# A change to a kernel

A Trainium2 kernel in Tile. Each change is traced through the code before it is run; then its result is given, and at the end why.

## The inputs

From the reference program:

~~~python
D_MODEL = 2048
BATCH = 1
SEQ = 512
DEPTH = 1
ATTN_WIDTH = D_MODEL // 2
HEAD_DIM_ATTN = 128
N_HEADS_ATTN = ATTN_WIDTH // HEAD_DIM_ATTN
DILATION_PATTERNS = ((128, 1), (512, 4), (2048, 16))
RET_WIDTH = D_MODEL // 2
N_HEADS_RET = 4
RET_V_DIM = RET_WIDTH // N_HEADS_RET
RET_QK_DIM = RET_V_DIM // 2
RET_CHUNK = 128
MIX_WIDTH = ATTN_WIDTH + RET_WIDTH
IN_SPLIT_SIZES = (ATTN_WIDTH, ATTN_WIDTH, ATTN_WIDTH, ATTN_WIDTH,
                  N_HEADS_RET * RET_QK_DIM, N_HEADS_RET * RET_QK_DIM, RET_WIDTH, RET_WIDTH)
IN_PROJ_WIDTH = sum(IN_SPLIT_SIZES)
IN_SPLIT_IDX = tuple(int(i) for i in np.cumsum(IN_SPLIT_SIZES)[:-1])
NORM_EPS = 1e-6
MASK_VALUE = -1e30
kernel_name = "hybrid_dilated_attn_retention_encoder"
_drawn_inputs = setup_inputs
def setup_inputs(seed: int = 0) -> dict:
    key = jax.random.key(seed)
    ks = jax.random.split(key, 10)
    f32 = jnp.float32
    x = jax.random.normal(ks[0], (BATCH, SEQ, D_MODEL), f32)
    c = jax.random.normal(ks[1], (BATCH, D_MODEL), f32)
    norm_gain = 1.0 + 0.02 * jax.random.normal(ks[2], (DEPTH, D_MODEL), f32)
    w_ada = 0.5 * D_MODEL ** -0.5 * jax.random.normal(ks[3], (DEPTH, D_MODEL, 3 * D_MODEL), f32)
    b_ada = 0.02 * jax.random.normal(ks[4], (DEPTH, 3 * D_MODEL), f32)
    w_in = D_MODEL ** -0.5 * jax.random.normal(ks[5], (DEPTH, D_MODEL, IN_PROJ_WIDTH), f32)
    w_out = MIX_WIDTH ** -0.5 * jax.random.normal(ks[6], (DEPTH, MIX_WIDTH, D_MODEL), f32)
    gamma = 1.0 - jnp.exp2(-5.0 - jnp.arange(N_HEADS_RET, dtype=f32))
    base_logit = jnp.log(gamma) - jnp.log1p(-gamma)
    ret_decay_logit_f = base_logit[None] + 0.1 * jax.random.normal(ks[7], (DEPTH, N_HEADS_RET), f32)
    ret_decay_logit_b = base_logit[None] + 0.1 * jax.random.normal(ks[8], (DEPTH, N_HEADS_RET), f32)
    final_gain = 1.0 + 0.02 * jax.random.normal(ks[9], (D_MODEL,), f32)
    return {"x": x, "c": c, "norm_gain": norm_gain, "w_ada": w_ada, "b_ada": b_ada,
            "w_in": w_in, "w_out": w_out, "ret_decay_logit_f": ret_decay_logit_f,
            "ret_decay_logit_b": ret_decay_logit_b, "final_gain": final_gain}
def setup_inputs(seed=0):
    import zlib
    import numpy as np
    out = dict(_drawn_inputs(seed))
    spreads = {}
    factors = {'norm_gain': 8.0, 'b_ada': 3.662, 'final_gain': 2.789}
    for name, (base, spread) in spreads.items():
        noise = np.random.default_rng([zlib.crc32(name.encode()), seed]).standard_normal(out[name].shape)
        drawn = base * np.exp(spread * noise) if base else spread * noise
        out[name] = __import__('jax').numpy.asarray(drawn.astype(out[name].dtype))
    for name, factor in factors.items():
        out[name] = (out[name] * factor).astype(out[name].dtype)
    return out
~~~

## The kernel

This version passes the check below. Parts that the changes do not touch are left out, as marked.

~~~python
import math
from contextlib import ExitStack
import concourse.bass as bass
import concourse.tile as tile
from concourse import mybir
from concourse.masks import make_identity
from concourse._compat import with_exitstack
F32 = mybir.dt.float32
F32R = mybir.dt.float32r
I32 = mybir.dt.int32
AF = mybir.ActivationFunctionType
ALU = mybir.AluOpType
AX = mybir.AxisListType
PSUM = bass.MemoryType.PSUM
P = 128
D = 2048
S = 512
NT = S // P
NK = D // P
HD = 128
N_HEADS_A = 8
RET_V = 256
EPS = 1e-6
SLOPES = [2.0 ** (-8.0 * (h + 1.0) / N_HEADS_A) for h in range(N_HEADS_A)]
SCALE = HD ** -0.5
MASK = -1e30
TW = 2 * S - P
OFF = S - P
OFF_QA, OFF_KA, OFF_VA, OFF_ZA = 0, 1024, 2048, 3072
OFF_QR, OFF_KR, OFF_VR, OFF_ZR = 4096, 4608, 5120, 6144
UC = 256
CHUNKS = [1, 2, 2, 3, 4, 4]
N_PERSIST = 2
MORE_AT, MORE = 2, 5
ADA_SPAN = 0.65
TAB_SPAN = 16
WARM = 4, 1, 1
FIRST_W = OFF_KA + UC
LAG = 3
RAW, RAW1, WB, LOOK, LEAD, LEAD0, LEAD1, EB, YB = 3, 3, 3, 2, 4, 2, 8, 1, 22
LINE = 16
GR = 2
GATE_RATE = 0.9
N_FIRST = 13
AR = 3
@with_exitstack
def trunk_kernel(ctx, tc, x, c, norm_gain, w_ada, b_ada, w_in, w_out, dec_f, dec_b, final_gain, out):
    nc = tc.nc
    x2, o2 = x[0], out[0]
    wi, wo, wa = w_in[0], w_out[0], w_ada[0]
    const = ctx.enter_context(tc.tile_pool(name="const", bufs=1))
    wp = ctx.enter_context(tc.tile_pool(name="wp", bufs=2))
    psP = ctx.enter_context(tc.tile_pool(name="psP", bufs=4, space=PSUM))
    psA = ctx.enter_context(tc.tile_pool(name="psA", bufs=3, space=PSUM))
    psM = ctx.enter_context(tc.tile_pool(name="psM", bufs=1, space=PSUM))
    small = ctx.enter_context(tc.tile_pool(name="small", bufs=8))
    def bank(pool, nm):
        return pool.tile([P, 512], F32, tag="b", name=nm)
    turn = [0]
    def bank4(nm):
        turn[0] += 1
        return bank(psA if turn[0] % 4 else psM, nm)
    def f32(ap):
        return ap.bitcast(F32)
    early = {"on": True, "n": 0, "lead": LEAD0}
    def raw_tile():
        early["n"] += 1
        if early["on"] and early["n"] % 2 == 0:
            return aap.tile([P, 1024], F32, tag="raw1", name="raw1", bufs=RAW1)
        return wp.tile([P, 1024], F32, tag="raw", name="raw", bufs=RAW)
    def rsqrt_mean(dst, ss, inv_n, n):
        ms = small.tile([P, 4], F32, tag="ms", name="ms")
        nc.vector.tensor_scalar(ms[:, :n], ss, inv_n, EPS, op0=ALU.mult, op1=ALU.add)
        nc.gpsimd.tensor_tensor(dst, ms[:, :n], mhalf[:, :n], op=ALU.pow)
    def mm3(o, lh, ll, rh, rl, start, stop, swap=False):
        nc.tensor.matmul(o, lh, rh, start=start, stop=False, skip_group_check=True)
        for a, b in ((ll, rh), (lh, rl)) if swap else ((lh, rl), (ll, rh)):
            nc.tensor.matmul(o, a, b, start=False, stop=stop and b is (rl if swap else rh), skip_group_check=True)
    hp_scope = ExitStack()
    hp = hp_scope.enter_context(tc.tile_pool(name="hp", bufs=1, side="right"))
    hh = [hp.tile([P, S], F32R, name=f"hh{k}") for k in range(NK)]
    groups = [range(sum(CHUNKS[:i]), sum(CHUNKS[: i + 1])) for i in range(len(CHUNKS))]
    xt_tiles = {i: hp.tile([P, len(g), S], F32, tag=f"g{i}", name=f"xT{i}") for i, g in enumerate(groups) if i}
    xT = {k: xt_tiles[i][:, k - groups[i][0], :] for i in xt_tiles for k in groups[i]}
    hl = [None] * NK
    xn_scope = ExitStack()
    aap = xn_scope.enter_context(tc.tile_pool(name="aap", bufs=2, side="right"))
    x3_scope = ExitStack()
    x3p = x3_scope.enter_context(tc.tile_pool(name="x3p", bufs=1, side="right"))
    x_scope = ExitStack()
    xp = x_scope.enter_context(tc.tile_pool(name="xp", bufs=1, side="right"))
    c_row = xp.tile([NK, P], F32, name="c_row")
    bg_row = xp.tile([48, P], F32, name="bg_row")
    raw0 = [xp.tile([P, NK, P], F32, name=f"raw0{b}") for b in range(2)]
    xn = [(x3p if t == 3 else xp).tile([P, D], F32, name=f"xt{t}") for t in range(NT)]
    def load0(q, b, i):
        q.dma_start(
            raw0[b][:, i * 8 : (i + 1) * 8],
            wa[i * 8 * P : (i + 1) * 8 * P, b * D : b * D + P].rearrange("(a p) f -> p a f", p=P),
        )
    nc.gpsimd.dma_start(c_row, c.rearrange("b (k p) -> (b k) p", p=P))
    for q, t, a, b in ((nc.scalar, 0, 0, 1024), (nc.sync, 0, 1024, D), (nc.scalar, 1, 0, D), (nc.scalar, 2, 0, D)):
        q.dma_start(xn[t][:, a:b], x2[t * P : (t + 1) * P, a:b])
    for i in range(2):
        for b in range(2):
            load0(nc.sync, b, i)
    nc.sync.dma_start(xn[3], x2[3 * P : S, :])
    raw_w = raw_tile()
    nc.sync.dma_start(raw_w[:, : 2 * UC], wi[0:P, FIRST_W : FIRST_W + 2 * UC])
    ssx = const.tile([P, NT, 2], F32, name="ssx")
    rsx = const.tile([P, NT], F32, name="rsx")
    ident = const.tile([P, P], F32, name="ident")
    make_identity(nc, ident)
    ones = const.tile([P, P], F32, name="ones")
    nc.gpsimd.memset(ones, 1.0)
    ones_r = const.tile([P, 1], F32R, name="ones_r")
    mhalf = const.tile([P, 4], F32, name="mhalf")
    nc.gpsimd.memset(mhalf, -0.5)
    mln2 = const.tile([P, 1], F32, name="mln2")
    nc.gpsimd.memset(mln2, -math.log(2.0))
    nc.gpsimd.dma_start(bg_row[0:32, :], b_ada[:, 0 : 2 * D].rearrange("b (k p) -> (b k) p", p=P))
    nc.gpsimd.dma_start(bg_row[32:48, :], norm_gain.rearrange("b (k p) -> (b k) p", p=P))
    ct = const.tile([P, NK], F32, name="ct")
    ce = const.tile([P, NK], F32, name="ce")
    av = const.tile([P, NK], F32, name="av")
    sv = const.tile([P, NK], F32, name="sv")
    md = const.tile([P, 2 * NK], F32, name="md")
    pin = tc.keep_in_program_order
    marks = {}
    def after(ins, ref):
        tc.add_manual_dep(
            ins.ins,
            ref.ins.name,
            mybir.DependencyInfo(mybir.DependencyClass.NoSync, mybir.DependencyReason.DATA),
            reason="after",
        )
    def conv(src, n, at, pin_low=None):
        both = wp.tile([P, 1024 + 128], F32R, tag="w", name="w", bufs=WB)
        hi, lo = both[:, at : at + 512], both[:, at + 512 : at + 1024]
        dh, dl = hi[:, :n], lo[:, :n]
        if len(src.shape) == 3:
            dh = dh.rearrange("p (k f) -> p k f", k=src.shape[1])
            dl = dl.rearrange("p (k f) -> p k f", k=src.shape[1])
        c1 = nc.scalar.copy(dh, src)
        if pin_low is not None:
            pin_low.append(lambda: pin(nc.vector.tensor_tensor(dl, src, f32(dh), op=ALU.subtract)))
            pin(c1)
            return hi, lo
        c2 = nc.vector.tensor_tensor(dl, src, f32(dh), op=ALU.subtract)
        marks["split"] = c2
        marks["conv"] = marks.get("conv", 0) + 1
        if marks["conv"] < 3:
            after(c1, marks["hh"])
            after(c2, marks["hl"])
        return hi, lo
    def make_h(k, nk, k_first):
        tmp = aap.tile([P, S], F32, tag="ht", name="ht", bufs=4)
        a, b = av[:, k : k + 1], sv[:, k : k + 1]
        ins = nc.scalar.activation(hh[k], xT[k], AF.Identity, scale=a, bias=b)
        if k_first == 1:
            marks["hh"] = ins
            nc.vector.tensor_scalar(tmp, xT[k], a, b, op0=ALU.mult, op1=ALU.add)
        else:
            nc.scalar.activation(tmp, xT[k], AF.Identity, scale=a, bias=b)
        tmps[k] = tmp
    def make_hl(k, nk, k_first):
        if k == k_first:
            i = [g[0] for g in groups].index(k)
            new = hp.tile([P, nk, S], F32R, tag=f"g{i}", name=f"hl{k}")
            for j in range(nk):
                hl[k + j] = new[:, j, :]
        nc.vector.tensor_tensor(hl[k], tmps[k], f32(hh[k]), op=ALU.subtract)
    tmps = {}
    def h_pieces(k0, nk):
        return [(lambda f=f, k=k: f(k, nk, k0)) for f in (make_h, make_hl) for k in range(k0, k0 + nk)]
    def ada_pieces(k0, nk):
        n = nk * P
        acc = aap.tile([P, 2, 4 * P], F32, tag="aacc", name="aacc")
        npc = 2048 // (2 * n)
        raws = {}
        def load(kr):
            raw = aap.tile([P, 2048], F32, tag="araw", name="araw", bufs=AR)
            rv = raw[:, : npc * 2 * n].rearrange("p (a b f) -> p a b f", a=npc, b=2)
            src = wa[kr * P : (kr + npc) * P, 0 : 2 * D].rearrange(
                "(a p) (b f) -> p a b f", p=P, b=2
            )[:, :, :, k0 * P : k0 * P + n]
            for b in range(2):
                nc.sync.dma_start(rv[:, :, b], src[:, :, b])
            raws[kr] = rv
        def add(kr):
            rv = raws[kr]
            for a in range(npc):
                if kr + a == 0:
                    first = nc.scalar.activation(acc[:, :, :n], rv[:, a], AF.Copy, scale=ct[:, 0:1])
                    if k0 in (1, 3):
                        after(first, marks["hh"])
                else:
                    ins = nc.vector.scalar_tensor_tensor(
                        acc[:, :, :n], rv[:, a], ct[:, kr + a : kr + a + 1], acc[:, :, :n],
                        op0=ALU.mult, op1=ALU.add,
                    )
                    if k0 in (1, 3) and kr + a == 1:
                        after(ins, marks["hl"])
        def sums():
            ks = slice(k0, k0 + nk)
            sl = slice(NK + k0, NK + k0 + nk)
            if k0 == 1:
                ps = bank(psM, "psm")
                for b in range(2):
                    for j in range(nk):
                        nc.tensor.matmul(
                            ps[:, b * nk + j : b * nk + j + 1], acc[:, b, j * P : (j + 1) * P], ones[:, 0:1],
                            start=b + j == 0, stop=b + j == nk, skip_group_check=True,
                        )
                nc.vector.tensor_tensor(sv[:, ks], ps[:, 0:nk], bg[:, ks], op=ALU.add)
                nc.vector.tensor_tensor(av[:, ks], ps[:, nk : 2 * nk], bg[:, sl], op=ALU.add)
                marks["hl"] = nc.vector.tensor_tensor(
                    av[:, ks], av[:, ks], bg[:, 32 + k0 : 32 + k0 + nk], op=ALU.mult
                )
                return
            for b in range(2):
                if b == 0 or nk > 2:
                    ps = bank(psM, "psm")
                    o = 0
                for j in range(nk):
                    cs = slice(o + j * P, o + (j + 1) * P)
                    nc.tensor.transpose(ps[:, cs], acc[:, b, j * P : (j + 1) * P], ident)
                for j in range(nk):
                    junk = aap.tile([P, P], F32, tag="junk", name="junk")
                    col = b * NK + k0 + j
                    cs = slice(o + j * P, o + (j + 1) * P)
                    nc.scalar.activation(junk, ps[:, cs], AF.Identity, accum_out=md[:, col : col + 1])
                o += nk * P
            nc.vector.tensor_tensor(sv[:, ks], md[:, ks], bg[:, ks], op=ALU.add)
            nc.vector.tensor_tensor(av[:, ks], md[:, sl], bg[:, sl], op=ALU.add)
            nc.vector.tensor_tensor(av[:, ks], av[:, ks], bg[:, 32 + k0 : 32 + k0 + nk], op=ALU.mult)
        krs = list(range(0, NK, npc))
        def step(i):
            if i >= AR:
                add(krs[i - AR])
            if i < len(krs):
                load(krs[i])
        return (
            [(lambda i=i: step(i)) for i in range(len(krs) + AR)]
            + [sums]
            + h_pieces(k0, nk)
        )
    bg = const.tile([P, 48], F32, name="bg")
    def turn_rows():
        pin(nc.tensor.transpose(ps0[:, 64:112], bg_row, ident[0:48, 0:48]))
    def rows():
        pin(nc.vector.tensor_copy(bg, ps0[:, 64:112]))
        pin(nc.vector.tensor_scalar_add(bg[:, 16:32], bg[:, 16:32], 1.0))
    def silu_c_pe():
        pin(nc.tensor.transpose(ps0[:, 0:NK], c_row, ident[0:NK, 0:NK]))
    def silu_c():
        pin(nc.scalar.activation(ce, ps0[:, 0:NK], AF.Exp, scale=-1.0))
        pin(nc.vector.tensor_scalar_add(ce, ce, 1.0))
        pin(nc.vector.reciprocal(ce, ce))
        pin(nc.vector.tensor_tensor(ct, ps0[:, 0:NK], ce, op=ALU.mult))
    psa = bank(psA, "psa")
    psk = bank(psA, "psk")
    ps0 = bank(psA, "ps0")
    psk3 = bank(psM, "psk3")
    row0 = xp.tile([1, 2 * P], F32, name="row0")
    def sums0(b, i):
        for a in range(8 * i, 8 * i + 8):
            pin(
                nc.tensor.matmul(
                    psa[0:1, b * P : (b + 1) * P], ct[:, a : a + 1], raw0[b][:, a, :],
                    start=a + b == 0, stop=a == NK - 1, skip_group_check=True,
                )
            )
    def sums0_turned():
        pin(nc.scalar.copy(row0, psa[0:1, 0 : 2 * P]))
        for b in range(2):
            pin(nc.tensor.transpose(psa[:, 256 + b : 257 + b], row0[:, b * P : (b + 1) * P], ident[0:1, 0:1]))
    def shift_scale0():
        pin(nc.vector.tensor_tensor(sv[:, 0:1], psa[:, 256:257], bg[:, 0:1], op=ALU.add))
        pin(nc.vector.tensor_tensor(av[:, 0:1], psa[:, 257:258], bg[:, NK : NK + 1], op=ALU.add))
        pin(nc.vector.tensor_tensor(av[:, 0:1], av[:, 0:1], bg[:, 32:33], op=ALU.mult))
    def squares_a(t):
        sa = xp.tile([P, 1024], F32, tag="sqa", name="sqa")
        marks["sq"] = pin(nc.scalar.activation(sa, xn[t][:, 0:1024], AF.Square, accum_out=ssx[:, t, 0:1]))
    def squares(t):
        sd = aap.tile([P, 1024], F32, tag="aacc", name="sqd")
        v = xn[t][:, 1024:2048]
        pin(nc.vector.tensor_tensor_reduce(sd, v, v, 1.0 / D, EPS, ALU.mult, ALU.add, ssx[:, t, 1:2]))
    def factor(t):
        ms = small.tile([P, 1], F32, tag="ms1", name="ms1", bufs=2)
        pin(
            nc.vector.scalar_tensor_tensor(
                ms, ssx[:, t, 0:1], 1.0 / D, ssx[:, t, 1:2], op0=ALU.mult, op1=ALU.add
            )
        )
        nc.gpsimd.tensor_tensor(rsx[:, t : t + 1], ms, mhalf[:, 0:1], op=ALU.pow)
    def scaled(t, a, b):
        v = xn[t][:, a:b]
        marks["sc"] = pin(nc.vector.tensor_scalar_mul(v, v, rsx[:, t : t + 1]))
    psx = {}
    def k0_part(t):
        o = psk3[:, 0:P] if t == 3 else psk[:, t * P : (t + 1) * P]
        pin(nc.tensor.transpose(o, xn[t][:, 0:P], ident))
    BANKS = (1, 5), (5, 8), (8, 12), (12, 16)
    def turned(t, b, late=False):
        ps = psx[t, b] = bank(psM if late else psP, "psx")
        for k in range(*BANKS[b]):
            j = k - BANKS[b][0]
            ins = nc.tensor.transpose(ps[:, j * P : (j + 1) * P], xn[t][:, k * P : (k + 1) * P], ident)
            if not late:
                pin(ins)
    def evacuated(t, b, eng, late=False):
        k0, k1 = BANKS[b]
        for i, g in enumerate(groups):
            lo, hi = max(g[0], k0), min(g[-1] + 1, k1)
            if i and lo < hi:
                dst = xt_tiles[i][:, lo - g[0] : hi - g[0], t * P : (t + 1) * P]
                src = psx[t, b][:, (lo - k0) * P : (hi - k0) * P].rearrange("p (k f) -> p k f", k=hi - lo)
                marks[eng] = eng(dst, src)
                if not late:
                    pin(marks[eng])
    act, dve = nc.scalar.copy, nc.vector.tensor_copy
    hl[0] = hp.tile([P, 1, S], F32R, tag="g0", name="hl0")[:, 0, :]
    tmp0 = aap.tile([P, S], F32, tag="ht", name="ht", bufs=4)
    def h0_high(cols, src):
        marks["hh"] = pin(nc.scalar.activation(hh[0][:, cols], src, AF.Identity, scale=av[:, 0:1], bias=sv[:, 0:1]))
    def h0_sum(cols, src):
        pin(nc.vector.tensor_scalar(tmp0[:, cols], src, av[:, 0:1], sv[:, 0:1], op0=ALU.mult, op1=ALU.add))
    def h0_low(cols):
        marks["hl"] = pin(nc.vector.tensor_tensor(hl[0][:, cols], tmp0[:, cols], f32(hh[0][:, cols]), op=ALU.subtract))
    def warm(n, ps):
        for _ in range(n):
            o = ps[:, 128:512].rearrange("p (a f) -> p a f", a=3)
            pin(nc.tensor.matmul(o, ones, ident.unsqueeze(1).to_broadcast([P, 3, P]), start=True, stop=True))
    A, B = slice(0, 3 * P), slice(3 * P, S)
    warm(WARM[0], psk3)
    squares_a(0)
    squares(0)
    factor(0)
    silu_c_pe()
    scaled(0, 0, P)
    scaled(0, P, 1024)
    silu_c()
    warm(WARM[1], psk3)
    k0_part(0)
    turned(0, 0)
    turned(0, 1)
    scaled(0, 1024, D)
    turned(0, 2)
    turned(0, 3)
    evacuated(0, 0, act)
    evacuated(0, 1, act)
    for t in (1, 2):
        squares_a(t)
        squares(t)
        factor(t)
    warm(WARM[2], psk3)
    turn_rows()
    sums0(0, 0)
    evacuated(0, 2, act)
    evacuated(0, 3, act)
    for t in (1, 2):
        scaled(t, 0, P)
        scaled(t, P, 1024)
        k0_part(t)
        turned(t, 0)
        turned(t, 1)
        evacuated(t, 0, act)
        evacuated(t, 1, act)
        sums0(t % 2, t // 2)
    sums0(1, 1)
    scaled(1, 1024, D)
    scaled(2, 1024, D)
    rows()
    squares_a(3)
    squares(3)
    factor(3)
    turned(1, 2)
    sums0_turned()
    pinned = []
    first_w = conv(raw_w[:, : 2 * UC], 2 * UC, LINE, pinned)
    shift_scale0()
# ... lines 383 to 398 left out
    def last_rows(b):
        if b == 1:
            v = xn[3][:, 1024:D]
            after(nc.vector.tensor_scalar_mul(v, v, rsx[:, 3:4]), marks["sc"])
        turned(3, b, True)
        evacuated(3, b, dve if b else act, True)
    late = [lambda b=b: last_rows(b) for b in range(4)]
    x_scope.close()
    dlt = const.tile([P, TW], F32, name="dlt")
    lcn = const.tile([P, TW], F32, name="lcn")
    lg = const.tile([P, 8], F32, name="lg")
    nlg = const.tile([P, 8], F32, name="nlg")
    def table_pieces(scratch):
        V = nc.vector
# ... lines 413 to 415 left out
        def p0():
            nc.gpsimd.iota(ti, pattern=[[1, TW]], base=-OFF, channel_multiplier=-1)
            V.tensor_copy(dlt, ti)
            nc.scalar.activation(lcn, dlt, AF.Abs)
        def p1():
            V.tensor_single_scalar(t2, lcn, 256.0, op=ALU.is_le)
            V.tensor_single_scalar(lcn, lcn, 64.0, op=ALU.is_le)
        def p2():
            V.tensor_single_scalar(ti, ti, 15, op=ALU.bitwise_and)
            V.scalar_tensor_tensor(lcn, ti, 0.0, lcn, op0=ALU.is_equal, op1=ALU.add)
        def p3():
            V.tensor_single_scalar(ti, ti, 3, op=ALU.bitwise_and)
            V.scalar_tensor_tensor(t2, ti, 0.0, t2, op0=ALU.is_equal, op1=ALU.mult)
        def p4():
            V.tensor_tensor(lcn, lcn, t2, op=ALU.add)
            V.tensor_scalar(t2, lcn, 2.0, math.log(2.0), op0=ALU.is_equal, op1=ALU.mult)
        def p5():
            V.tensor_scalar(tf, lcn, 3.0, math.log(3.0), op0=ALU.is_equal, op1=ALU.mult)
            V.tensor_tensor(t2, t2, tf, op=ALU.add)
        def p6():
            V.tensor_scalar(tf, lcn, 0.0, MASK, op0=ALU.is_equal, op1=ALU.mult)
            V.tensor_tensor(lcn, t2, tf, op=ALU.add)
        def p7():
# ... lines 439 to 441 left out
            e8 = small.tile([P, 8], F32, tag="e8", name="e8", bufs=1)
            z8 = small.tile([P, 8], F32, tag="z8", name="z8", bufs=1)
            q8 = small.tile([P, 8], F32, tag="q8", name="q8", bufs=1)
# ... lines 445 to 459 left out
    gap = ctx.enter_context(tc.tile_pool(name="gap", bufs=1))
    gap.tile([P, 24], F32, name="gap")
    yp = ctx.enter_context(tc.tile_pool(name="yp", bufs=YB))
    ytiles = [None] * NK
    def y_new(k):
        ytiles[k] = yp.tile([P, S], F32, tag="y", name=f"y{k}")
        return ytiles[k]
# ... lines 467 to 469 left out
    place = {"T": LINE, "N": 0}
    def shared_conv(ats, c0s, k0, nk):
        m = len(c0s)
        lo_c = min(c0s)
        st = {}
        def ld():
            if k0 == 0 and lo_c == FIRST_W:
                assert m == 2
            elif "raw" not in st:
                raw = raw_tile()
                rv = raw[:, : nk * m * UC].rearrange("p (k f) -> p k f", k=nk)
                nc.sync.dma_start(
                    rv,
                    wi[k0 * P : (k0 + nk) * P, lo_c : lo_c + m * UC].rearrange("(k p) f -> p k f", p=P),
                )
                st["raw"] = rv
        def cv(j):
            off = (c0s[j] - lo_c) // UC
            if nk == 1:
                if k0 == 0 and lo_c == FIRST_W:
                    st[0] = first_w
                if off // 2 not in st:
                    a, b = off // 2 * 512, min(off // 2 * 512 + 512, m * UC)
                    st[off // 2] = conv(st["raw"][:, 0, a:b], b - a, ats[j])
                w = st[off // 2]
                o = off % 2 * UC
                return w[0][:, o : o + UC], w[1][:, o : o + UC]
            return conv(st["raw"][:, :, off * UC : (off + 1) * UC], nk * UC, ats[j])
        return [(ld, lambda j=j: cv(j)) for j in range(m)]
    def run_queue():
        while queue:
            f = queue.pop(0)
            if f is None:
                return
            f()
# ... lines 505 to 520 left out
    def flush_one():
        item, wt = pending.pop(0)
        item["mm"](wt)
        if not hold_queue:
            run_queue()
    def flush():
        while loaded or pending:
            feed(None)
    def unit_items(mode, c0, k0, nk, pss, start, stop, post, cvf=None, leave=False):
        items = []
        hold = {}
        ks = list(range(k0, k0 + nk))
        for a in range(0, nk, 2):
            kk = ks[a : a + 2]
            def ld(a=a):
                m = min(4, nk - a)
                raw = raw_tile()
                nc.sync.dma_start(
                    raw[:, : m * UC].rearrange("p (k f) -> p k f", k=m),
                    wi[(k0 + a) * P : (k0 + a + m) * P, c0 : c0 + UC].rearrange(
                        "(k p) f -> p k f", p=P
                    ),
                )
                hold["raw", a] = raw
            def cv(a=a, kk=kk):
                raw = hold["raw", a // 4 * 4]
                at = 0 if leave and a + 2 >= nk else place[mode]
                return conv(raw[:, (a % 4) * UC : (a % 4 + len(kk)) * UC], len(kk) * UC, at)
            def mm(wt, kk=kk, last=(a + 2 >= nk)):
# ... lines 550 to 554 left out
                if mode == "T":
                    for ft in range(2):
                        fs = slice(ft * P, (ft + 1) * P)
                        for j, k in enumerate(kk):
                            mm3(
                                ps[ft], wh[:, j, fs], wl[:, j, fs], hh[k], hl[k],
                                start and k == k0, stop and k == k0 + nk - 1, k == 0,
                            )
                else:
                    for t in range(NT):
                        o = ps[t // 2][:, (t % 2) * UC : (t % 2 + 1) * UC]
                        ts = slice(t * P, (t + 1) * P)
                        for j, k in enumerate(kk):
                            mm3(
                                o, hh[k][:, ts], hl[k][:, ts], wh[:, j, :], wl[:, j, :],
                                start and k == k0 and t % 2 == 0, stop and k == k0 + nk - 1,
                            )
                if last:
# ... lines 573 to 576 left out
    cur = {}
    def split(hi, lo, src, scale=1.0):
        nc.scalar.activation(hi, src, AF.Copy, scale=scale)
        if scale == 1.0:
            nc.vector.tensor_tensor(lo, src, f32(hi), op=ALU.subtract)
        else:
            nc.vector.scalar_tensor_tensor(lo, src, scale, f32(hi), op0=ALU.mult, op1=ALU.subtract)
    def ev_split(key, scale, g):
        def ev(srcs):
            for i in range(2):
                h = pools["w"].tile([P, 512], F32R, tag=f"{key}h{i}", name=f"{key}h{i}", bufs=1)
                l = pools["w"].tile([P, 512], F32R, tag=f"{key}l{i}", name=f"{key}l{i}", bufs=1)
                split(h, l, srcs[i], scale)
                cur[f"{key}h{i}", g], cur[f"{key}l{i}", g] = h, l
        return ev
    spare = {}
    def ev_v(g, alt=False):
        def ev(srcs):
            if alt:
                if "v" not in spare:
                    spare["v"] = [yp.tile([P, 512], F32R, tag="y", name=f"vx{i}") for i in range(4)]
                h, l = spare["v"][:2], spare["v"][2:]
            else:
                h = [pools["w"].tile([P, 512], F32R, tag=f"vh{i}", name=f"vh{i}", bufs=1) for i in range(2)]
                l = [pools["w"].tile([P, 512], F32R, tag=f"vl{i}", name=f"vl{i}", bufs=1) for i in range(2)]
            for i in range(2):
                split(h[i], l[i], srcs[i])
            cur["vh", g], cur["vl", g] = h, l
        return ev
    def vpart(v, j, es=slice(0, UC)):
        return v[j // 2][:, j % 2 * UC : (j % 2 + 1) * UC][:, es]
    def ev_z(g, alt=False):
        def ev(srcs):
            if alt and "g" not in spare:
                spare["g"] = [yp.tile([P, 512], F32, tag="y", name=f"gx{i}") for i in range(2)]
            for i in range(2):
                if alt:
                    s = spare["g"][i]
                else:
                    s = pools["w"].tile([P, 512], F32, tag=f"g{i}", name=f"g{i}", bufs=1)
                e = pools["w"].tile([P, 512], F32, tag="e", name="e", bufs=EB)
# ... lines 618 to 624 left out
    def pair_units(g):
        return {
            "q": ("T", OFF_QA + g * UC, ev_split("q", SCALE, g)),
            "k": ("T", OFF_KA + g * UC, ev_split("k", 1.0, g)),
            "v": ("N", OFF_VA + g * UC, ev_v(g)),
            "z": ("T", OFF_ZA + g * UC, ev_z(g)),
        }
    def attention(hd, i2):
        st = {}
        def begin():
            for n in ("qh", "ql", "kh", "kl", "g"):
                st[n] = cur[f"{n}{i2}", hd // 2]
            st["vh"], st["vl"] = cur["vh", hd // 2], cur["vl", hd // 2]
            wk = pools["w"]
            ad = wk.tile([P, TW], F32, tag="tab", name="ad", bufs=1)
            nc.scalar.activation(ad, dlt, AF.Abs, scale=SLOPES[hd])
            nc.vector.tensor_tensor(ad, lcn, ad, op=ALU.subtract)
            st["ad"] = ad
            st["pth"] = wk.tile([P, NT, S], F32R, tag="pth", name="pth", bufs=1)
            st["ptl"] = wk.tile([P, NT, S], F32R, tag="ptl", name="ptl", bufs=1)
        def scores(tiles):
            wk = pools["w"]
            pts = []
            for i in tiles:
# ... lines 649 to 651 left out
                pt = wk.tile([P, S], F32, tag="p", name="pt", bufs=2)
                nm = small.tile([P, 1], F32, tag="nm", name="nm")
                den = small.tile([P, 1], F32, tag="den", name="den")
# ... lines 655 to 663 left out
        def trans():
            for i, (pt, den) in st["p"]:
                qs = slice(i * P, (i + 1) * P)
                tp_ = bank4("tp")
                for j in range(NT):
                    nc.tensor.transpose(tp_[:, j * P : (j + 1) * P], pt[:, j * P : (j + 1) * P], ident)
                tv = tp_.rearrange("p (j t) -> p j t", j=NT)
                nc.scalar.copy(st["pth"][:, :, qs], tv)
                nc.vector.tensor_tensor(
                    st["ptl"][:, :, qs], tv, f32(st["pth"][:, :, qs]), op=ALU.subtract
                )
        def pv():
            op = bank4("op")
            es = slice(i2 * P, (i2 + 1) * P)
            for j in range(NT):
                mm3(
                    op, vpart(st["vh"], j, es), vpart(st["vl"], j, es),
                    st["pth"][:, j, :], st["ptl"][:, j, :], j == 0, j == NT - 1,
                )
            nc.vector.tensor_tensor(y_new(hd), op, st["g"], op=ALU.mult)
        return [
            begin, lambda: scores((0, 1)), None, None, trans, lambda: scores((2, 3)), None, None,
            trans, None, None, pv, None,
        ]
    def retention(r, i2):
        st = {}
        def begin():
# ... lines 691 to 694 left out
            dt = wk.tile([P, TW], F32, tag="tab", name="dt", bufs=1)
# ... lines 696 to 702 left out
            st["pth"] = wk.tile([P, NT, S], F32R, tag="pth", name="pth", bufs=1)
            st["ptl"] = wk.tile([P, NT, S], F32R, tag="ptl", name="ptl", bufs=1)
            st["ss"] = small.tile([P, 4], F32, tag="ss", name="ss")
            st["ops"] = []
        def scores(tiles):
            wk = pools["w"]
            for j in tiles:
                js = slice(j * P, (j + 1) * P)
                sp = bank4("sp")
                mm3(sp, st["kh"][:, js], st["kl"][:, js], st["qh"], st["ql"], True, True)
                pt = wk.tile([P, S], F32, tag="p", name="pt", bufs=2)
                nc.vector.tensor_tensor(pt, sp, st["dt"][:, OFF - P * j : OFF - P * j + S], op=ALU.mult)
                nc.scalar.copy(st["pth"][:, j, :], pt)
                nc.vector.tensor_tensor(st["ptl"][:, j, :], pt, f32(st["pth"][:, j, :]), op=ALU.subtract)
        def pv(b):
# ... lines 718 to 727 left out
            for i in (2 * b, 2 * b + 1):
                o = op[:, (i % 2) * RET_V : (i % 2 + 1) * RET_V]
                sc = pools["w"].tile([P, RET_V], F32, tag="yn", name="sc", bufs=2)
                nc.scalar.activation(sc, o, AF.Square, accum_out=st["ss"][:, i : i + 1])
            if b == 1:
                st["rs"] = small.tile([P, 4], F32, tag="rs", name="rs")
                rsqrt_mean(st["rs"], st["ss"], 1.0 / RET_V, 4)
        def fin():
            tps = [bank4("tp") for _ in range(2)]
            for i in range(NT):
                o = st["ops"][i // 2][:, (i % 2) * RET_V : (i % 2 + 1) * RET_V]
                gsrc = cur[f"g{i // 2}", 20 + r][:, (i % 2) * RET_V : (i % 2 + 1) * RET_V]
                yn = pools["w"].tile([P, RET_V], F32, tag="yn", name="yn", bufs=2)
                nc.vector.scalar_tensor_tensor(
                    yn, o, st["rs"][:, i : i + 1], gsrc, op0=ALU.mult, op1=ALU.mult
                )
                for f in range(2):
                    nc.tensor.transpose(
                        tps[f][:, i * P : (i + 1) * P], yn[:, f * P : (f + 1) * P], ident
                    )
            for f in range(2):
                y = y_new(8 + 2 * r + f)
                if f:
                    nc.scalar.copy(y, tps[f])
                else:
                    nc.vector.tensor_copy(y, tps[f])
        first = [
            begin, lambda: scores((0, 1)), None, lambda: scores((2, 3)), None, None,
            lambda: pv(0), None, lambda: pv(1), None,
        ]
        return first, [fin, None]
    def heads(g):
        return attention(2 * g, 0) + attention(2 * g + 1, 1)
    pu = [pair_units(g) for g in range(4)]
    ph1 = [pu[g][n] for g in range(4) for n in "qkvz"][:N_FIRST]
    NU = len(ph1)
    persist = [[bank(psP, "pp") for _ in range(2)] for u in range(N_PERSIST)]
    accs = {}
    apart = []
    begun = set()
    keep_now = {}
    GROUPS = [[0], [1]] + [list(range(i, NU, 4)) for i in (2, 3, 4, 5)]
    ORDER = [u for g in GROUPS for u in g]
    for u in range(N_PERSIST, NU):
        accs[u] = [yp.tile([P, 512], F32, tag="y", name=f"acc{u}_{i}") for i in range(2)]
    wk_scope = ExitStack()
    k0 = 0
    agenda = {}
    fed = 0
    for i, f in enumerate(late):
        agenda.setdefault(LEAD1 + LOOK + i, []).append(f)
    def plan(fs, start, span):
        for i, f in enumerate(fs):
            agenda.setdefault(start + (i * span) // len(fs), []).append(f)
    def open_more():
        x3_scope.close()
        pools["more"] = xn_scope.enter_context(tc.tile_pool(name="more", bufs=1, side="right"))
    agenda.setdefault(LEAD1 + LOOK + len(late), []).append(open_more)
    more = {}
    def add_more(u, i):
        nc.vector.tensor_tensor(accs[u][i], accs[u][i], more[u, i], op=ALU.add)
    def open_wk():
        xn_scope.close()
        pools["w"] = wk_scope.enter_context(tc.tile_pool(name="wk", bufs=1))
        pools["dec"] = pools["w"].tile([P, 104], F32, name="dec")[:, 0:8]
        tabs = pools["w"].tile([P, NT * S], F32, tag="pth", name="tabs", bufs=1)
        plan(table_pieces(tabs), fed + 1, TAB_SPAN)
    def feed_next(item):
        nonlocal fed
        feed(item)
        fed += 1
        for f in agenda.pop(fed - 1, ()):
            f()
    for ci, nk in enumerate(CHUNKS):
        lastc = ci == len(CHUNKS) - 1
        early["on"] = ci < len(CHUNKS) - 2
        items = []
        order = ORDER
        if (len(CHUNKS) - 1 - ci) % 2:
            order = order[::-1]
        if lastc:
            order = list(range(NU))
        leaving = {u for u, v in zip(order, order[1:]) if ph1[u][0] == "T" and ph1[v][0] == "N"}
        cvs = {}
        if nk <= 2:
            for g in GROUPS:
                per = 4 // nk
                for i in range(0, len(g), per):
                    part = g[i : i + per]
                    for u, f in zip(part, shared_conv(
                        [0 if u in leaving else place[ph1[u][0]] for u in part], [ph1[u][1] for u in part], k0, nk
                    )):
                        cvs[u] = f
        loose = [u for u in order if u >= N_PERSIST]
        kept, keep_now = keep_now, {} if lastc else {loose[-1]: None}
        if ci == MORE_AT:
            apart = [(u, i) for u in loose[1:-1:3] for i in range(2)][:MORE]
        if ci == MORE_AT + 2:
            plan([(lambda u=u, i=i: add_more(u, i)) for u, i in apart], fed + 1, 12)
        for u in order:
            mode, c0, ev = ph1[u]
            def post(ps, u=u, ev=ev, lastc=lastc, keep_now=keep_now, away=apart if ci == MORE_AT else ()):
                if u in keep_now:
                    keep_now[u] = ps
                    return
                if u >= N_PERSIST:
                    for i in range(2):
                        if (u, i) in away:
                            more[u, i] = pools["more"].tile([P, 512], F32, name=f"more{u}_{i}")
                            nc.scalar.copy(more[u, i], ps[i])
                        elif u not in begun:
                            nc.scalar.copy(accs[u][i], ps[i])
                        else:
                            nc.vector.tensor_tensor(accs[u][i], accs[u][i], ps[i], op=ALU.add)
                    begun.add(u)
                if lastc:
                    src = accs[u] if u >= N_PERSIST else ps
                    if u < 4:
                        ev(src)
                    else:
                        queue.append(lambda: ev(src))
                    if u % 4 == 3:
                        queue.extend(heads(u // 4))
            if u < N_PERSIST:
                pss = lambda u=u: persist[u]
                start, stop = ci == 0, lastc
            elif u in kept:
                pss = lambda u=u, kept=kept: kept[u]
                start, stop = False, u not in keep_now
            else:
                pss = lambda: [bank(psA, "pw") for _ in range(2)]
                start, stop = True, u not in keep_now
            items += unit_items(mode, c0, k0, nk, pss, start, stop, post, cvs.get(u), u in leaving)
        if not lastc:
            n2 = CHUNKS[ci + 1]
            nxt = []
            for i in range(0, n2, 4):
                nxt += ada_pieces(k0 + nk + i, min(4, n2 - i))
            before_last = ci == len(CHUNKS) - 2
            span = int(len(items) * ADA_SPAN) if before_last else len(items)
            plan(nxt, fed + LAG, span)
            if before_last:
                agenda.setdefault(fed + LAG + span, []).append(open_wk)
        if ci == 0:
            for it in items:
                it["load"]()
        else:
            early["lead"] = LEAD1
        for it in items:
            feed_next(it)
        k0 += nk
    def gate_pieces(h):
        st = {}
        gs = slice(2 * D + h * 512, 2 * D + (h + 1) * 512)
        def load(kr):
            raws[h * NK + kr] = pools["w"].tile([P, 512], F32, tag="graw", name="graw", bufs=GR)
            nc.sync.dma_start(raws[h * NK + kr], wa[kr * P : (kr + 1) * P, gs])
        def add(kr):
            raw = raws[h * NK + kr]
            if kr == 0:
                st["acc"] = pools["w"].tile([P, 512], F32, tag="gacc", name="gacc", bufs=1)
                ins = nc.vector.tensor_scalar_mul(st["acc"], raw, ct[:, 0:1])
            else:
                ins = nc.vector.scalar_tensor_tensor(
                    st["acc"], raw, ct[:, kr : kr + 1], st["acc"], op0=ALU.mult, op1=ALU.add
                )
            after(ins, marks["split"])
        def parts():
            st["parts"] = conv(st["acc"], 512, LINE)
        def total():
            row = pools["w"].tile([1, 512], F32, tag="grow", name="grow", bufs=1)
            nc.sync.dma_start(row, b_ada[0:1, gs])
            ps = bank4("psg")[0:1, :]
            for i in range(2):
                nc.tensor.matmul(ps, ones_r, st["parts"][i], start=i == 0, stop=i == 1)
            nc.vector.tensor_tensor(row, row, ps, op=ALU.add)
            nc.sync.dma_start(grow_d[0:1, h * 512 : (h + 1) * 512], row)
        return load, add, parts, total
    dramp = ctx.enter_context(tc.tile_pool(name="dramp", bufs=1, space=bass.MemoryType.DRAM))
    grow_d = dramp.tile([1, D], F32, name="grow_d")
# ... lines 908 to 912 left out
        def step(n=n):
            if n >= GR:
                gp[(n - GR) // NK][1]((n - GR) % NK)
            if n < 4 * NK:
                gp[n // NK][0](n % NK)
# ... lines 918 to 922 left out
    def some_gate(due):
        gcount[0] += 1
        while gate and (due is None or gcount[0] * GATE_RATE >= n_gate - len(gate)):
            f = gate.pop(0)
            if f is not None:
                f()
            if due is not None:
                break
    held = []
    def whole(mode, c0, post, leave):
        def pss():
            while len(held) > 1:
                f = queue.pop(0)
                if f is not None:
                    f()
            held.append(c0)
            return [bank(psP, "pp") for _ in range(2)]
        for it in unit_items(mode, c0, 0, NK, pss, True, True, post, leave=leave):
            feed_next(it)
            if c0 >= OFF_QR:
                some_gate(True)
    def run_unit(unit, after=(), leave=False):
        mode, c0, ev = unit
        def post(ps):
            def evac():
                ev(ps)
                held.pop(0)
            queue.append(evac)
            queue.extend(after)
        whole(mode, c0, post, leave)
    rest = [pu[g][n] for g in range(4) for n in "qkvz"][N_FIRST:]
# ... lines 954 to 978 left out
            def ld(kk=kk):
                raw = raw_tile()
                nc.sync.dma_start(
                    raw.rearrange("p (k f) -> p k f", k=per),
                    wo[kk[0] * P : (kk[0] + per) * P, c0 : c0 + n].rearrange("(k p) f -> p k f", p=P),
                )
                hold["raw", kk[0]] = raw
            def cv(kk=kk):
                raw = hold["raw", kk[0] // per * per]
                return conv(raw[:, (kk[0] % per) * n : (kk[0] % per) * n + 512], 512, LINE if n == 512 or kk[0] == 0 else 0)
# ... lines 989 to 1005 left out
    def post_g(dg, outs):
        for t in range(NT):
            queue.extend([lambda t=t: finish(t, dg * 512, 512, outs[t], dg), None])
    def ysplit(k):
        nc.scalar.copy(yh[k], ytiles[k])
        nc.vector.tensor_tensor(yl[k], ytiles[k], f32(yh[k]), op=ALU.subtract)
    some_gate(None)
    g0 = out_items(0, 512, lambda: [(bank(psP, "po"), True) for _ in range(NT)], lambda o: post_g(0, o))
    nf = LEAD + LOOK
    for n, it in enumerate(g0[:nf]):
# ... lines 1016 to 1021 left out
    opA = ctx.enter_context(tc.tile_pool(name="opA", bufs=1, side="right"))
    for k in range(NK):
        hi = opA.tile([P, S], F32R, name=f"yh{k}")
        lo = opA.tile([P, S], F32R, name=f"yl{k}")
# ... lines 1026 to 1031 left out
    def first(wt):
        mm_first(wt)
        yh[0], yl[0] = y0
# ... lines 1035 to 1048 left out
    opB = ctx.enter_context(tc.tile_pool(name="opB", bufs=1))
    res = []
    for t in range(NT):
        res.append(opB.tile([P, D], F32, name=f"res{t}"))
    fbc = opB.tile([P, D], F32, name="fbc")
    gbc = opB.tile([P, D], F32, name="gbc")
    ssf = opB.tile([P, NT, 5], F32, name="ssf")
    sst = opB.tile([P, NT], F32, name="sst")
    rsf = opB.tile([P, NT], F32, name="rsf")
    def gate_row(s):
        nc.sync.dma_start(gbc[:, s], grow_d[0:1, s].to_broadcast([P, s.stop - s.start]))
    def columns(g):
        cs = slice(g * 512, (g + 1) * 512)
        gs = slice(g * 512, 1792 if g == 3 else (g + 1) * 512)
        fg = final_gain.rearrange("(a d) -> a d", a=1)
        return (
            [lambda: gate_row(gs)]
            + [lambda t=t: nc.sync.dma_start(res[t][:, cs], x2[t * P : (t + 1) * P, cs]) for t in range(NT)]
            + [lambda: nc.sync.dma_start(fbc[:, cs], fg[0:1, cs].to_broadcast([P, 512]))]
        )
    def finish(t, c0, n, ps, slot):
        cs = slice(c0, c0 + n)
        tmp = opB.tile([P, 512], F32, tag="otmp", name="otmp", bufs=2)
        if slot < 4:
            nc.vector.tensor_tensor(tmp[:, :n], ps, gbc[:, cs], op=ALU.mult)
            ps = tmp[:, :n]
        nc.vector.tensor_tensor(res[t][:, cs], res[t][:, cs], ps, op=ALU.add)
        ss = ssf[:, t, slot : slot + 1]
        if slot < 4:
            nc.scalar.activation(tmp[:, :n], res[t][:, cs], AF.Square, accum_out=ss)
        else:
            nc.vector.tensor_tensor_reduce(
                tmp[:, :n], res[t][:, cs], res[t][:, cs], 1.0, 0.0, ALU.mult, ALU.add, ss
            )
        if slot == 3:
            nc.vector.reduce_sum(sst[:, t : t + 1], ssf[:, t, 0:4], axis=AX.X)
            nc.vector.tensor_scalar(sst[:, t : t + 1], sst[:, t : t + 1], 1.0 / D, EPS, op0=ALU.mult, op1=ALU.add)
        if slot == 4:
            ms = small.tile([P, 4], F32, tag="ms", name="ms")
# ... lines 1088 to 1092 left out
    def store(t):
        cuts = (0, 256, 640, 1024, 1408, 1728, D)
        for i in range(6):
            v = res[t][:, cuts[i] : cuts[i + 1]]
            if i in (1, 4):
                nc.scalar.activation(v, v, AF.Copy, scale=rsf[:, t : t + 1])
            else:
                nc.vector.tensor_scalar_mul(v, v, rsf[:, t : t + 1])
            (nc.scalar if i == 4 else nc.sync).dma_start(o2[t * P : (t + 1) * P, cuts[i] : cuts[i + 1]], v)
    def run_items(items, side):
        done = 0
        for n, it in enumerate(items):
            feed(it)
            upto = min(len(side), (len(side) * (n + 1) + len(items) - 1) // len(items))
            for f in side[done:upto]:
                f()
            done = upto
    side = [lambda k=k: ysplit(k) for k in [*range(ny, NK), 0]] + columns(0)
    def last_load(k, i):
        if i == 0:
# ... lines 1113 to 1118 left out
        raw = hold_ll["raw"]
        hi = yp.tile([P, 512], F32R, tag="y", name="lhi")
        lo = yp.tile([P, 512], F32R, tag="y", name="llo")
# ... lines 1122 to 1129 left out
    hold_ll = {}
    ll = [lambda k=k, i=i: last_load(k, i) for k in range(0, NK, 4) for i in range(2)]
    sides = [side, columns(1) + columns(2) + [lambda: gate_row(slice(1792, D))], ll[:5] + columns(3), ll[5:]]
    run_items(g0[nf:], sides[0])
    for dg in (1, 2):
        own = (lambda nm: bank(psP, nm)) if dg == 2 else bank4
        run_items(
            out_items(
                dg * 512, 512, lambda own=own: [(own("po"), True) for _ in range(NT)],
                lambda o, dg=dg: post_g(dg, o),
            ),
            sides[dg],
        )
    def halves():
        b = [bank4("po") for _ in range(2)]
        return [(b[t // 2][:, (t % 2) * 256 : (t % 2 + 1) * 256], t % 2 == 0) for t in range(NT)]
    def post3(outs):
        for t in range(NT):
            queue.extend([lambda t=t: finish(t, 1536, 256, outs[t], 3), None])
    run_items(out_items(1536, 256, halves, post3), sides[3])
    flush()
# ... lines 1151 to 1160 left out
_INS = ["x", "c", "norm_gain", "w_ada", "b_ada", "w_in", "w_out",
        "ret_decay_logit_f", "ret_decay_logit_b", "final_gain"]
def kernel(**inputs):
# ... lines 1164 to 1170 left out
    for name in _INS:
        a = _np.ascontiguousarray(inputs[name])
        arrays[f"in_{name}_dram"] = a
        args.append(nc.dram_tensor(f"in_{name}_dram", a.shape, _mybir.dt.from_np(a.dtype), kind="ExternalInput").ap())
    args.append(nc.dram_tensor("out_0_dram", (1, S, D), F32, kind="ExternalOutput").ap())
# ... lines 1176 to 1180 left out
~~~

## The check

Each version is built for the chip and then run in the instruction-level simulator with its race detector on. The run must end, and the outputs must be finite and agree with the reference within bounds. A version can fail by a data race, a semaphore race, a deadlock, NaN or inf, wrong values, a read of memory that it has not written, or a refusal by the build. The simulator fills memory that was never written with NaN and refuses most reads of bytes that still belong to an earlier tile. Tile gives a tile its slot at its first write; tiles of one tag take their slots in the order in which the code first writes them, while other ready work may be reordered; a deadlock over slots is found when the kernel is built.

## Change 1, to the kernel above

~~~diff
--- before.py
+++ after.py
@@ -31,7 +31,7 @@
 UC = 256
 CHUNKS = [1, 2, 2, 3, 4, 4]
 N_PERSIST = 2
-MORE_AT, MORE = 2, 5
+MORE_AT, MORE = 2, 9
 ADA_SPAN = 0.65
 TAB_SPAN = 16
 WARM = 4, 1, 1
@@ -154,7 +154,9 @@
             after(c2, marks["hl"])
         return hi, lo
     def make_h(k, nk, k_first):
-        tmp = aap.tile([P, S], F32, tag="ht", name="ht", bufs=4)
+        if (k - k_first) % 2 == 0:
+            tmps["pair"] = aap.tile([P, 2, 4 * P], F32, tag="aacc", name="ht")
+        tmp = tmps["pair"][:, (k - k_first) % 2, :]
         a, b = av[:, k : k + 1], sv[:, k : k + 1]
         ins = nc.scalar.activation(hh[k], xT[k], AF.Identity, scale=a, bias=b)
         if k_first == 1:
@@ -175,7 +177,7 @@
         return [(lambda f=f, k=k: f(k, nk, k0)) for f in (make_h, make_hl) for k in range(k0, k0 + nk)]
     def ada_pieces(k0, nk):
         n = nk * P
-        acc = aap.tile([P, 2, 4 * P], F32, tag="aacc", name="aacc")
+        accw = {}
         npc = 2048 // (2 * n)
         raws = {}
         def load(kr):
@@ -191,6 +193,9 @@
             rv = raws[kr]
             for a in range(npc):
                 if kr + a == 0:
+                    accw["t"] = aap.tile([P, 2, 4 * P], F32, tag="aacc", name="aacc")
+                acc = accw["t"]
+                if kr + a == 0:
                     first = nc.scalar.activation(acc[:, :, :n], rv[:, a], AF.Copy, scale=ct[:, 0:1])
                     if k0 in (1, 3):
                         after(first, marks["hh"])
@@ -202,6 +207,7 @@
                     if k0 in (1, 3) and kr + a == 1:
                         after(ins, marks["hl"])
         def sums():
+            acc = accw["t"]
             ks = slice(k0, k0 + nk)
             sl = slice(NK + k0, NK + k0 + nk)
             if k0 == 1:
@@ -321,7 +327,7 @@
                     pin(marks[eng])
     act, dve = nc.scalar.copy, nc.vector.tensor_copy
     hl[0] = hp.tile([P, 1, S], F32R, tag="g0", name="hl0")[:, 0, :]
-    tmp0 = aap.tile([P, S], F32, tag="ht", name="ht", bufs=4)
+    tmp0 = x3p.tile([P, S], F32, name="ht0")
     def h0_high(cols, src):
         marks["hh"] = pin(nc.scalar.activation(hh[0][:, cols], src, AF.Identity, scale=av[:, 0:1], bias=sv[:, 0:1]))
     def h0_sum(cols, src):
@@ -785,7 +791,7 @@
     agenda.setdefault(LEAD1 + LOOK + len(late), []).append(open_more)
     more = {}
     def add_more(u, i):
-        nc.vector.tensor_tensor(accs[u][i], accs[u][i], more[u, i], op=ALU.add)
+        after(nc.vector.tensor_tensor(accs[u][i], accs[u][i], more[u, i], op=ALU.add), marks["split"])
     def open_wk():
         xn_scope.close()
         pools["w"] = wk_scope.enter_context(tc.tile_pool(name="wk", bufs=1))
@@ -821,9 +827,9 @@
         loose = [u for u in order if u >= N_PERSIST]
         kept, keep_now = keep_now, {} if lastc else {loose[-1]: None}
         if ci == MORE_AT:
-            apart = [(u, i) for u in loose[1:-1:3] for i in range(2)][:MORE]
+            apart = [(u, 0) for u in loose[1 : 1 + MORE]]
         if ci == MORE_AT + 2:
-            plan([(lambda u=u, i=i: add_more(u, i)) for u, i in apart], fed + 1, 12)
+            plan([(lambda u=u, i=i: add_more(u, i)) for u, i in apart], fed + 1, 3 * MORE)
         for u in order:
             mode, c0, ev = ph1[u]
             def post(ps, u=u, ev=ev, lastc=lastc, keep_now=keep_now, away=apart if ci == MORE_AT else ()):
~~~

### Trace

1. Hunks in order.
 - `MORE` goes 5 -> 9: the number of `more{u}_{i}` tiles ([P,512] F32, 2 KiB each) in pool `more`.
 - `make_h` drops tag `ht` (4 x 2 KiB) and takes a [P,2,512] tile of tag `aacc` per two k, kept in `tmps["pair"]`.
 - `ada_pieces` makes its `aacc` tile inside `add(0)` through `accw["t"]`, and `sums` reads it from there.
 - `tmp0` moves to `x3p` as a 2 KiB tile `ht0`.
 - `add_more` gets a NoSync edge to `marks["split"]`.
 - `apart` becomes `(u, 0)` for `loose[1:10]`.
 - The `add_more` plan gets span 27 in place of 12.

2. Space. While `more` is open, `aap` has lost 8 KiB (`ht`), and `more` has grown from 5 x 2 = 10 to 9 x 2 = 18 KiB. The net is 0, so that phase needs what it needed before. While `x3p` is open, `aap` is 8 KiB smaller and `x3p` 2 KiB larger. No phase grows.

3. Shapes in `make_h`. `tmps["pair"][:, (k - k_first) % 2, :]` is [P,512], equal to `xT[k]` and `hh[k]`. With nk=2 there is one pair; with nk=3 there are (k0,k0+1) and (k0+2); with nk=4 there are two. `(k - k_first) % 2 == 0` holds at k_first, so the pair always exists before half 1 is used. `tmps[k] = tmp` keeps each view under its own k, so overwriting `tmps["pair"]` loses nothing.

4. Can the two `aacc` slots deadlock? Take nk=4. `acc` holds slot A from `add(0)` to its last read in `sums`. The first pair takes B, and the second takes A after `sums`, which is earlier in the code and waits on no pair. The `make_hl` calls then read both pairs. The next `acc` takes B once `make_hl` for k0 and k0+1 has read it; those calls are planned before the next chunk's pieces, because the last piece lies below `fed + LAG + span` and the next plan starts at the next chunk's `fed + LAG`. The `sqd` tiles of `squares` come before all of them and are dead after their own instruction. There is no cycle.

5. `accw`. `add(0)` sets `accw["t"]` when `kr + a == 0`, and `acc = accw["t"]` follows on each turn. The dictionary is local to one `ada_pieces` call. The first write is the `AF.Copy` activation over `[:, :, :n]`, and the later accumulations and `sums` cover only those n columns. Every byte read has a writer.

6. `tmp0`. `h0_sum` writes it and `h0_low` reads it; their calls fall in lines 383 to 398, which are left out. `x3p` closes in `open_more` at agenda index 8 + 2 + 4 = 14, after that pinned prologue. The new tile in `x3p` is created after `xp` was opened, as `hl0` in `hp` is, so late creation is in use already. Nothing wrong is visible here.

7. Which accumulators go apart? NU = 13, and ORDER = 0,1,2,6,10,3,7,11,4,8,12,5,9. At ci=2, (5-2)%2 = 1 reverses it, and `loose` = 9,5,12,8,4,11,7,3,10,6,2. `loose[1:10]` = 5,12,8,4,11,7,3,10,6. Unit 9 arrives kept from ci=1 and unit 2 is kept for ci=3; neither is in the list. All nine entered `begun` at ci=0. Bank 0 is copied to `more[u,0]`, while bank 1 takes the ordinary add. The sum is complete if each `add_more` runs before unit u is consumed at ci=5.

8. The edge. `marks["split"]` is a DVE subtract already traced, and `add_more` is on DVE too. The edge points backward in the code, so it forms no cycle by itself.

9. Timing of `add_more` against the pool's life. MORE_AT + 2 = 4. At ci=4, nk=4, so `unit_items` makes `range(0, 4, 2)` = 2 items per unit, 26 in all. Write F for `fed` before that chunk. Both plans use this F, since nothing is fed between them.
 - The adds sit at F + 1 + (27i)//9 = F+1, F+4, F+7, F+10, F+13, F+16, F+19, F+22, F+25.
 - ci=4 is also `before_last`: `span = int(26 * 0.65)` = 16, and `agenda.setdefault(fed + LAG + span, []).append(open_wk)` puts `open_wk` at F + 3 + 16 = F+19.

10. What does `open_wk` close? `xn_scope.close()`. `pools["more"] = xn_scope.enter_context(...)` put `more` in that scope, so `more` closes at F+19. Within F+19, add i=6 was appended by the earlier `plan`, so it runs first and is safe. Adds i=7 (unit 10) and i=8 (unit 6) run at F+22 and F+25 and read `more[10,0]` and `more[6,0]` from a closed pool. Before the change the last add was at F + 1 + (4*12)//5 = F+10, nine items before the close.

11. Are those bytes given away? The next line opens `wk` on the left, with `tabs` (8 KiB), `dec`, and later `pth`, `ptl` and the head tiles. Roughly, the right side held `hp` 64 KiB, `aap` about 45 and `more` 18; the left holds `yp` 44, the weight tiles about 25, the tables and constants. That nearly fills the roughly 208 KiB the Trainium skill's SBUF page gives as usable, so `wk` must lie over the freed region, with `more` nearest to it. `table_pieces` starts at F+21 and writes `tabs`, so new owners appear around the two late reads.

12. Does any line close this? The new `after(..., marks["split"])` only holds the add later on DVE and does not extend the tile's life. No printed line keeps `more` open for i=7 and 8. If releases counted the late readers, `wk` would merely wait for them; the printed lines do not show that such a read is accepted once its scope is closed.

13. Weighing. The `aacc` sharing, the `accw` timing, the space and the accumulation sets all hold. The schedule of the adds does not: two of nine reads come after their pool was handed back, on every run of the trace. The expected first failure is a read of a released tile whose bytes belong to another owner. A builder refusal, a cycle with the release, or a race with the writers of `wk` are the weaker alternatives.

Verdict before the run: it reads memory that it has not written, or goes out of bounds (chance of passing: 10 in 100).

### Result

The version passed the check. It also gave the right result on a Trainium2 chip.

## Why change 1 passed

A near version deadlocked:

~~~text
DeadlockException: Deadlock detected!
Tile hl5_1133 (needed by I-1134, InstTensorTensor from kernel.py::172) is waiting for a slot of tag 'g3' of pool 'hp' (bufs=1); all of that tag's slots are held by xT3_94.
Tile ht_1135 (needed by I-1137, InstActivation from kernel.py::164) is waiting for a slot of tag 'ht' (without tag= or offset=, a tile's tag is its name) of pool 'aap' (bufs=2); all of that tag's slots are held by ht_1082, ht_1107.
Tile w_1395 (needed by I-1396, InstTensorCopy from kernel.py::144) is waiting for a slot of tag 'w' (without tag= or offset=, a tile's tag is its name) of pool 'wp' (bufs=3); all of that tag's slots are held by w_1333, w_1353, w_1375.
[cut]
~~~

From that version to this one (the hunks that bear on the fault; 5 others are left out):

~~~diff
--- before.py
+++ after.py
@@ -155,5 +155,7 @@
         return hi, lo
     def make_h(k, nk, k_first):
-        tmp = aap.tile([P, S], F32, tag="ht", name="ht", bufs=2)
+        if (k - k_first) % 2 == 0:
+            tmps["pair"] = aap.tile([P, 2, 4 * P], F32, tag="aacc", name="ht")
+        tmp = tmps["pair"][:, (k - k_first) % 2, :]
         a, b = av[:, k : k + 1], sv[:, k : k + 1]
         ins = nc.scalar.activation(hh[k], xT[k], AF.Identity, scale=a, bias=b)
@@ -173,9 +175,8 @@
     tmps = {}
     def h_pieces(k0, nk):
-        order = [(f, k0 + j - d) for j in range(nk + 1) for f, d in ((make_h, 0), (make_hl, 1)) if 0 <= j - d < nk]
-        return [(lambda f=f, k=k: f(k, nk, k0)) for f, k in order]
+        return [(lambda f=f, k=k: f(k, nk, k0)) for f in (make_h, make_hl) for k in range(k0, k0 + nk)]
     def ada_pieces(k0, nk):
         n = nk * P
-        acc = aap.tile([P, 2, 4 * P], F32, tag="aacc", name="aacc")
+        accw = {}
         npc = 2048 // (2 * n)
         raws = {}
~~~

The tightest place is the tag `g{i}` in `hp` (one slot). `hl{k}` reuses the slot of `xT{i}`, so the first `make_hl` of a chunk can write only after every `make_h` of that chunk has read `xT`. All nk temporaries must therefore be live together. The near version had `ht` with `bufs=2`. For chunk 5,6,7 its order was make_h(5), make_h(6), make_hl(5), make_h(7). The message shows the circle: `hl5_1133` waits for `g3`, held by `xT3_94`; `ht_1135`, likely make_h(7)'s, waits for `ht_1082` and `ht_1107`, likely those of 5 and 6, which only `make_hl` frees.

Here `h_pieces` runs all `make_h` first, and `tmps["pair"]` packs two temporaries into each `aacc` tile. Two slots hold four temporaries, enough for nk = 4. `sums` has been traced by then, so `acc` can give up its slot without waiting for a pair.

The two `add_more` calls traced after `open_wk` are harmless. By the description of Tile, a tile's release depends on all its accessors, so an overlapping `wk` tile waits for the late add. That add reads only `accs` and `more` and is ordered after an earlier split, so it needs nothing from `wk`. Whether `wk` overlaps `more` is not printed.

The trace in hindsight. Step 12 went wrong: "the printed lines do not show that such a read is accepted once its scope is closed". It named the harmless alternative, that `wk` "would merely wait", then ranked the opposite first. It treated the Python moment of `xn_scope.close()` as the end of the tile's life. Tile traces first, and makes each release depend on all accessors; scheduling comes afterwards. The positions in steps 9 and 10 recount correctly (F+22 and F+25 after F+19), but they are trace positions, not times of release. Step 13's "on every run of the trace" inherits the mistake.

Step 4 reached "There is no cycle" while testing only `aacc`. It never visited `new = hp.tile([P, nk, S], F32R, tag=f"g{i}"...)`, which ties the first `make_hl` to all the chunk's `make_h` calls. The printed order `for f in (make_h, make_hl) for k in ...` and two halves in each of two slots would have closed it. Its conclusion holds, its reasons were incomplete.

To carry over. When temporaries move into a shared tag, count how many must be live before the first consumer can get its own slot, including a consumer that reuses its producer's input slot. A Tile read traced after its pool's scope closes should be judged by releases that depend on all accessors, not by the position of the close.
